# A change to a kernel

A Trainium2 kernel in raw Bass. Each change is traced through the code before it is run; then its result is given, and at the end why.

## The inputs

From the reference program:

~~~python
D_MODEL = 1024
BATCH = 1
SEQ = 512
DEPTH = 2
N_MIXERS = 2
SSM_GROUP = 16
SSM_GROUPS = D_MODEL // SSM_GROUP
SSM_STATE = 64
CONV_WIDTH = 3
FFN_HIDDEN = ((8 * D_MODEL + 3 * 256 - 1) // (3 * 256)) * 256
N_SSM_LAYERS = (DEPTH + 1) // 2
N_CONV_LAYERS = DEPTH // 2
RMS_EPS = 1e-6
DT_MIN = 1e-3
DT_MAX = 1e-1
N_ATTN_LAYERS = (DEPTH + 1) // 2
N_HGRN_LAYERS = DEPTH // 2
ATTN_HEAD_DIM = 64
ATTN_HEADS = D_MODEL // ATTN_HEAD_DIM
DILATED_PATTERNS = ((128, 1), (512, 4), (2048, 16))
N_GROUPS = len(DILATED_PATTERNS)
ROPE_THETA = 10000.0
HGRN_EXPAND = 128
HGRN_HEADS = D_MODEL // HGRN_EXPAND
HGRN_DK = HGRN_EXPAND
HGRN_DV = D_MODEL // HGRN_HEADS
HGRN_CHUNK = 64
D_FF = 4 * D_MODEL
LN_EPS = 1e-5
DEEPNORM_ALPHA = (2 * DEPTH) ** 0.25
DEEPNORM_BETA = (8 * DEPTH) ** -0.25
F32 = jnp.float32
_drawn_inputs = setup_inputs
def setup_inputs(seed=0):
    out = dict(first_inputs(seed))
    for name, value in second_inputs(seed + 1).items():
        if name != "x":
            out[name + "_2"] = value
    return out
def setup_inputs(seed=0):
    import zlib
    import numpy as np
    out = dict(_drawn_inputs(seed))
    spreads = {}
    factors = {'norm1_g': 4.498,
     'norm2_g': 6.319,
     'b_ada': 2.91,
     'ssm_a_re': 64.0,
     'ssm_a_im': 47.384,
     'ssm_log_step': 55.64,
     'ssm_b_re': 64.0,
     'ssm_b_im': 64.0,
     'ssm_c_re': 64.0,
     'ssm_c_im': 64.0,
     'final_g': 2.819,
     'hgrn_norm_g_2': 24.077,
     'lb_logits_2': 8.0}
    for name, (base, spread) in spreads.items():
        noise = np.random.default_rng([zlib.crc32(name.encode()), seed]).standard_normal(out[name].shape)
        drawn = base * np.exp(spread * noise) if base else spread * noise
        out[name] = __import__('jax').numpy.asarray(drawn.astype(out[name].dtype))
    for name, factor in factors.items():
        out[name] = (out[name] * factor).astype(out[name].dtype)
    return out
~~~

## The kernel

This version passes the check below. Parts that the changes do not touch are left out, as marked.

~~~python
import itertools
import math
from contextlib import ExitStack
import numpy as np
from concourse import mybir
from concourse.alu_op_type import AluOpType as ALU
F32 = mybir.dt.float32
F32R = mybir.dt.float32r
BF16 = mybir.dt.bfloat16
I32 = mybir.dt.int32
ACT = mybir.ActivationFunctionType
AX = mybir.AxisListType
P = 128
# ... lines 14 to 20 left out
CL = 8
NC_S5 = T // CL
# ... lines 23 to 55 left out
def half(h):
    return slice(h * H2, (h + 1) * H2)
# ... lines 58 to 61 left out
    before = 0 if n == 1 else 10 + 12 * (n - 2)
# ... lines 63 to 69 left out
    before = 0 if n == 1 else 8 + 10 * (n - 2)
# ... lines 71 to 93 left out
def build(nc, xT, xU, cT, cC, adap, adaw, bada, norms, s5a, s5bc, s5d, wstream, convw, lnp, hgn, lbl,
          rot, masks, hmask, consts, jsel, gsel, out):
    with ExitStack() as ctx:
# ... lines 97 to 99 left out
        def sb(name, shape, dt=F32, c=ctx):
            return c.enter_context(nc.sbuf_tensor(name, shape, dt))
        X = sb("X", [P, KT, T])
        cst = sb("cst", [P, 3 * P + 4])
        ident, ones_d, ones_h = cst[:, 0:P], cst[:, P:2 * P], cst[:, 2 * P:3 * P]
# ... lines 105 to 115 left out
        ada_land = [sb("ada_land" + str(i), [P, HALF], c=land) for i in range(4)]
        land.close()
        over = ExitStack()
        PT0 = []
        for h in range(2):
            sb("PT0_skip" + str(h), [P, 6 * T], c=over)
            PT0.append(sb("PT0_" + str(h), [P, 2, T], c=over))
        over.close()
        Gh = sb("Gh", [P, KT, T], F32R)
        Gl = sb("Gl", [P, KT, T], F32R)
        raw = sb("raw", [P, 2, HALF])
        PS = ctx.enter_context(nc.psum_tensor("PS", [P, 8, 512], F32))
        s5 = ExitStack()
        Et = sb("Et", [P, 2, 2, 9, 4, 16], c=s5)
        Ft = sb("Ft", [P, 2, 2, 4, 8, 16], c=s5)
        etmp = sb("etmp", [P, 2, 8, 4, 16], c=s5)
        ftmp = sb("ftmp", [P, 2, 4, 8, 16], c=s5)
        FG = sb("FG", [P, 2, 4, 8, 16], c=s5)
        Bb = sb("Bb", [P, 2, 2, 64], c=s5)
        pad = sb("pad", [P, 256], c=s5)
        AB_U = sb("AB_U", [P, 8, 16], c=s5)
        S5A = sb("S5A", [P, 3, 32], c=s5)
        prmi = sb("prmi", [P, 32], I32, c=s5)
        XU = sb("XU", [P, 64, NC_S5], c=s5)
        BC = sb("BC", [P, 4, 32, 16], c=s5)
        RHO = sb("RHO", [P, 32, NC_S5], c=s5)
        bada_s = sb("bada_s", [P, 48], c=s5)
        cs = sb("cs", [P, KT], c=s5)
        csb = sb("csb", [P, KT, 32], c=s5)
        arow = sb("arow", [P, T], c=s5)
        PH = sb("PH", [P, 7, 32], c=s5)
        SH = sb("SH", [P, 7, 32], c=s5)
        ct = sb("ct", [P, 2 * T], c=s5)
        GS = sb("GS", [P, P + 8], c=s5)
        ABg = sb("ABg", [P, 8, 16], c=s5)
        prm = sb("prm", [P, 24, 32], c=s5)
        yv = sb("yv", [P, T], c=s5)
        pad2 = sb("pad2", [P, 256], c=s5)
        CS = sb("CS", [P, 2, 32, NC_S5], c=s5)
        AP_ = sb("AP_", [P, 2, 9, 32], c=s5)
# ... lines 156 to 163 stand in the diff
        U_s = sb("U_s", [P, 4, 8, NC_S5], c=s5)
        rt = sb("rt", [P, 2, 4 * NC_S5], c=s5)
        Xin = sb("Xin", [P, 2, 4, NC_S5 + 1], c=s5)
        Yi = sb("Yi", [P, 8, 4, 16], c=s5)
        s5.close()
        ov = ExitStack()
        c_act1 = sb("c_act1", [P, D], c=ov)
        bada1 = sb("bada1", [P, 24], c=ov)
        sb("ov_skip", [P, KT * T - D - 24 - HALF], c=ov)
        adah = sb("adah", [P, 3, HALF], c=ov)
        ov.close()
        Hh = sb("Hh", [P, KT, T], F32R)
        Hl = sb("Hl", [P, KT, T], F32R)
        ws = ExitStack()
        Wh = sb("Wh", [P, 2, 2 * HALF], F32R, c=ws)
        Wl = sb("Wl", [P, 2, 2 * HALF], F32R, c=ws)
        ws.close()
        WhA, WlA, QKb = [], [], []
        for w, name in ((WhA, "WhA"), (WlA, "WlA")):
            for s in range(2):
                w.append(sb(name + str(s), [P, 8 * 384], F32R))
                QKb.append(sb(name + "_QK" + str(s), [P, 2, T]))
        tmp = sb("tmp", [P, 4, T])
        nv = sb("nv", [P, 3, T])
        mu = sb("mu", [P, T])
        SQA = nv[:, 1, :]
        at = ExitStack()
        ROT = tmp[:, 2:4, :]
        MK = sb("MK", [P, 4, 512], BF16, c=at)
        QK = sb("QK", [P, 6, T], c=at)
        V0 = sb("V0", [P, 6, P], c=at)
        V12 = sb("V12", [P, 4, 2 * P], c=at)
        QKT = ([QKb[x // 2][:, x % 2, :] for x in range(6)], [QK[:, x, :] for x in range(6)])
        swp = (mu, Rn)
        Pr = (nv[:, 0, :], sq[:, 0, :])
        PTX = (QKb[3][:, :, :], nv[:, 1:3, :])
        PT7 = (nv[:, 1, :], nv[:, 2, :])
        V0T = sq[:, 1, :]
        RK = sb("RK", [P, 10], c=at)
        at.close()
# ... lines 204 to 230 left out
        ada_pe, rho_done = sem("ada_pe"), sem("rho_done")
        x_in, js_in = sem("x_in"), sem("js_in")
        xu_in, xu2_in = sem("xu_in"), sem("xu2_in")
        late_in = sem("late_in")
        raw_in = [sem("raw_in0"), sem("raw_in1")]
        ada2_in = [sem("ada2_in0"), sem("ada2_in1")]
        ada1_in = [sem("ada1_in0"), sem("ada1_in1"), sem("ada1_in2")]
        ada2_used, c2_in, c2_act = sem("ada2_used"), sem("c2_in"), sem("c2_act")
        c1_in, c2_copy = sem("c1_in"), sem("c2_copy")
        split_h = sem("split_h")
        split_l = sem("split_l")
        acc_ready = sem("acc_ready")
        free_act = sem("free_act")
        free_dve = sem("free_dve")
        out_done = sem("out_done")
        v_ord = sem("v_ord")
        a_ord = sem("a_ord")
        nm_x = sem("nm_x")
        nm_sq = sem("nm_sq")
        nm_sa = sem("nm_sa")
        nm_mm = sem("nm_mm")
        nm_xs = sem("nm_xs")
        nm_mean = sem("nm_mean")
        nm_v = sem("nm_v")
        nm_r0 = sem("nm_r0")
        nm_t = sem("nm_t")
        nm_h = sem("nm_h")
        nm_l = sem("nm_l")
        nm_xb = sem("nm_xb")
        nm_m2, nm_ctr, nm_y = sem("nm_m2"), sem("nm_ctr"), sem("nm_y")
        acc_half = sem("acc_half")
        class Order:
            def __init__(self, eng, s):
                self.eng, self.s, self.n = eng, s, 0
            def step(self, ins):
                ins.then_inc(self.s, 1)
                self.n += 1
            def sync(self):
                self.eng.wait_ge(self.s, self.n)
            def link(self, ins):
# ... lines 271 to 277 stand in the diff
        hid_f = sem("hid_f")
        hid_h = sem("hid_h")
        hid_l = sem("hid_l")
        at_s = {n: sem("at_" + n) for n in (
            "swap",
            "qf",
            "swf",
            "qk",
            "v0t",
            "v0x",
            "v0",
            "v",
            "s",
            "max",
            "p",
            "pn",
            "pt",
            "ptc",
            "o",
            "otl",
            "rk")}
        def by_block(a, f):
            return a[:, 256 * f:256 * f + 256].rearrange("p (b r n) -> p r b n", b=4, r=2)
        def by_class2(a, f):
            return a[:, 256 * f:256 * f + 256].rearrange("p (r b n) -> p r b n", r=2, b=4)
        def w_part(w, wa, p, h, n):
            if P_ATTN <= p < P_ATTNO:
                return wa[p % 2][:, h * n:(h + 1) * n]
            return w[:, p % 2, h * HALF:h * HALF + n]
        def w_high(p, h, n):
            return w_part(Wh, WhA, p, h, n)
        def w_low(p, h, n):
            return w_part(Wl, WlA, p, h, n)
        def attn_bank(un, i):
            return (11 * un + i) % 4
        hg_s = {n: sem("hg_" + n) for n in (
            "sf",
            "f",
            "k1",
            "ln",
# ... lines 318 to 359 left out
        HID = {"A": 0, "CV": 22, "B": 30, "C": 52, "D": 84}
        @block.sync
        def _(sp):
            sp.dma_start(S5A[:, :, :], s5a).then_inc(s5a_in, 16)
            sp.dma_start(cs[:, :], cC).then_inc(c_in, 16)
            sp.dma_start(JS, jsel).then_inc(js_in, 16)
            sp.dma_start(X[:, :, :], xT).then_inc(x_in, 16)
            sp.dma_start(cst[:, 0:3 * P], consts[:, :]).then_inc(cst_in, 16)
            for a in range(2):
                sp.dma_start(raw[:, a, :], adap[a]).then_inc(raw_in[a], 16)
            sp.dma_start(BC[:, :, :, :], s5bc).then_inc(bc_in, 16)
            for i in range(4):
                sp.dma_start(ada_land[i][:, :], adap[2 + i]).then_inc(land_in[i], 16)
            for dst, src in ((NRM[:, :, :], norms), (bada_s[:, :], bada[:, 0:48]), (SD, s5d), (GS[:, :], gsel)):
                sp.dma_start(dst, src).then_inc(consts_in, 16)
            for a in range(6, N_ADA_PE):
                sp.wait_ge(ada_pe, a - 5)
                sp.dma_start(raw[:, a % 2, :], adap[a]).then_inc(raw_in[a % 2], 16)
            sp.dma_start(XU[:, 0:16, :], xU[:, 0:16, :]).then_inc(xu_in, 16)
            sp.dma_start(XU[:, 16:64, :], xU[:, 16:64, :]).then_inc(xu2_in, 16)
            for dst, src in ((LNP[:, :, :], lnp), (CW[:, :, :], convw), (HG[:, :], hgn), (LB[:, 0:2, :], lbl)):
                sp.dma_start(dst, src).then_inc(late_in, 16)
            def load(p, widths):
                for h in range(2):
                    if isinstance(p, int) and p == 0:
                        sp.wait_ge(ada_pe, N_ADA_PE - 1 + h)
                    else:
                        sp.wait_ge(split_l, 2 * p - 1 + h)
                    sp.dma_start(raw[:, h, 0:widths[h]], wstream[p][:, h * HALF:h * HALF + widths[h]]).then_inc(raw_in[h], 16)
            def load_run(first, end):
                with sp.Fori(0, end - first) as i:
                    load(first + i, half_width(first))
            def load_swiglu(first):
                load_run(first, first + 15)
                load(first + 15, half_width(first + 15))
                load(first + 16, half_width(first + 16))
            load(0, half_width(0))
            sp.wait_ge(s5_s["kz"], 1)
            for t in range(KT):
                sp.wait_ge(s5_s["kc"], t + 1)
# ... lines 400 to 406 stand in the diff
            load_run(P_CONVO, P_FFN_B)
            load_swiglu(P_FFN_B)
            load(P_ATTN, half_width(P_ATTN))
            load(P_ATTN + 1, half_width(P_ATTN + 1))
            sp.wait_ge(hid_l, HID["C"])
            for dst, src in ((ROT[:, :, :], rot[:, :, :]), (MK[:, :, :], masks[:, :, :])):
                sp.dma_start(dst, src).then_inc(late_in, 16)
            load_run(P_ATTN + 2, P_ATTNO)
            load_run(P_ATTNO, P_FFN_C + 2)
            sp.wait_ge(nm_x, tiles_done(5, 7, 1))
            for dst, src in ((HM[:, :], hmask[:, 0:64]), (RST[:, :], hmask[:, 4 * P:4 * P + T])):
                sp.dma_start(dst, src).then_inc(late_in, 16)
            load_run(P_FFN_C + 2, P_HGRN)
            load(P_HGRN, half_width(P_HGRN))
            load_run(P_HGRN + 1, P_HGRNO - 1)
            load_run(P_HGRNO - 1, N_PAIRS)
            sp.wait_ge(nm_l, normed_done(8, 7, 0))
            sp.dma_start(out[:, :, half(0)], X[:, :, half(0)]).then_inc(out_done, 16)
            for k in range(0, KT, 2):
                if k < 6:
                    sp.wait_ge(nm_l, normed_done(8, k + 1, 1))
                else:
                    sp.wait_ge(nm_y, 2)
                sp.dma_start(out[:, k:k + 2, half(1)], X[:, k:k + 2, half(1)]).then_inc(out_done, 16)
            sp.wait_ge(out_done, 16 * 5)
        @block.tensor
        def _(pe):
            mm = nc.tensor.matmul
            def norm_sums(n, h):
                ln, b, c = LN_INDEX.get(n), norm_bank(n, h), half(h)
                pe.wait_ge(nm_x, tiles_done(n, 7, h))
                if h == 0:
                    if ln is not None:
                        pe.wait_ge(nm_xs, 2 * ln + 1)
                        mm(PS[:, b + 1, c], ones_d, nv[:, 0, c], start=True, stop=True).then_inc(nm_mean, 1)
                    pe.wait_ge(nm_sa, square_adds_done(n, 7, 0))
                    mm(PS[:, b, c], ones_d, SQA[:, c], start=True, stop=True).then_inc(nm_mm, 1)
                    return
                pe.wait_ge(nm_sa, square_adds_done(n, 6, h))
                mm(PS[:, b, c], ones_d, SQA[:, c], start=True, stop=False)
# ... lines 447 to 451 left out
                mm(PS[:, b, c], ones_d, sq[:, 1, c], start=False, stop=True).then_inc(nm_mm, 1)
            pe.wait_ge(cst_in, 16)
            for k in range(KT):
                pe.wait_ge(nm_sq, k + 1)
                mm(PS[:, 7, :], ones_d, sq[:, k % 2, :], start=k == 0, stop=k == KT - 1).then_inc(nm_mm, 1)
            pe.wait_ge(s5_s["cact"], 1)
            for k in range(N_ADA_PE):
                if k == N_ADA_PE - 3:
                    pe.wait_ge(js_in, 16)
                    pe.wait_ge(s5_s["rn"], 1)
                    rr = Rn[0:1, :].rearrange("p (c j) -> p j c", j=CL)
                    for j in range(CL):
                        last = mm(PS[:, 5, 0:NC_S5], JS[:, j, :], rr[:, j, :], start=j == 0, stop=j == CL - 1)
                    last.then_inc(s5_s["ru"], 1)
                if 2 <= k < 6:
                    pe.wait_ge(land_in[k - 2], 16)
                    w = ada_land[k - 2][:, :]
                else:
                    pe.wait_ge(raw_in[k % 2], 16 if k < 2 else 32)
                    w = raw[:, k % 2, :]
                for a in range(4):
                    last = mm(PS[32 * a:32 * a + 32, 3, :], csb[:, k, :], w[:, a * T:(a + 1) * T], start=k == 0, stop=k == KT - 1, skip_group_check=True)
                last.then_inc(ada_pe, 1)
            pe.wait_ge(s5_s["row"], 1)
            for j in range(4):
                last = mm(PS[:, 4, 4 * j:4 * j + 4], arow[:, j * P:(j + 1) * P], ident.rearrange("p (a x) -> p a x", a=4)[:, :, 0], start=True, stop=True)
            last.then_inc(s5_s["col"], 1)
            def s5_transposes(t, c):
                pe.wait_ge(s5_s[("f", "f1")[c]], t + 1)
                if t or c:
                    pe.wait_ge(s5_s["ftc"], 2 * t + c)
                for i in range(4):
                    last = nc.tensor.transpose(PS[:, 1, i * P:(i + 1) * P], Ft[:, t % 2, c, i, :, :].rearrange("p j h -> p (j h)"), ident)
                last.then_inc(s5_s["tr"], 1)
            def s5_lags(t):
                b = t % 2
                pe.wait_ge(s5_s["bb"], t + 1)
                pe.wait_ge(s5_s["e"], t + 1)
                if t:
                    pe.wait_ge(s5_s["kc"], t)
# ... lines 492 to 505 stand in the diff
                for i in range(4):
                    pe.wait_ge(s5_s["u"], 8 * t + 2 * i + 2)
                    for c in range(2):
                        for e in range(2):
                            last = mm(PS[64 * e:64 * e + 64, 4, c * 256 + i * 64:c * 256 + i * 64 + 64],
                                      FT[:, c, i, 64 * e:64 * e + 64], U_s[:, t % 4, 4 * e + i, :], start=True, stop=True)
                last.then_inc(s5_s["inc"], 1)
            s5_transposes(0, 0)
            pe.wait_ge(s5_s["ab"], 1)
            mm(PS[:, 5, P:2 * P], GS[:, 0:P], ABg[:, :, :].rearrange("p g a -> p (g a)"), start=True, stop=True).then_inc(s5_s["sel"], 1)
            s5_transposes(0, 1)
            s5_increments(0)
            s5_lags(0)
            s5_transposes(1, 0)
            s5_transposes(1, 1)
            def s5_low(t):
                pe.wait_ge(s5_s["gh"], t + 1)
                if t == 0:
# ... lines 524 to 530 stand in the diff
                                  start=False, stop=True, skip_group_check=True)
                last.then_inc(s5_s["inter"], 1)
            def s5_back(t):
                pe.wait_ge(s5_s["yi"], t + 1)
                if t:
                    pe.wait_ge(s5_s["gl"], t)
                yp = PS[:, 7, :].rearrange("p (c j) -> p c j", j=CL)
                for j in range(CL):
                    for e in range(2):
                        r = slice(64 * e, 64 * e + 64)
                        last = mm(yp[r, :, j], Yi[r, j, :, :].rearrange("p g h -> p (g h)"), ident[r, 64 * e:64 * e + 64],
                                  start=j == 0, stop=True, skip_group_check=True)
                last.then_inc(s5_s["y"], 1)
            def ssm_first(k):
                pe.wait_ge(s5_s["gl"], k + 1)
                for m in range(4):
                    c0 = (k // 4) * HALF + (k % 4) * 512 + m * P
                    o = PS[:, m, :]
                    mm(o, Wh[:, 0, c0:c0 + P], Gl[:, k, :], start=k == 0, stop=False)
                    mm(o, Wl[:, 0, c0:c0 + P], Gh[:, k, :], start=False, stop=False)
                    last = mm(o, Wh[:, 0, c0:c0 + P], Gh[:, k, :], start=False, stop=k == KT - 1)
                    if k == KT - 1:
                        last.then_inc(acc_ready, 1)
            for t in range(KT):
                b = t % 2
                pe.wait_ge(s5_s["xin"], t + 1)
                pe.wait_ge(s5_s["abu"], 1)
                if t:
                    pe.wait_ge(s5_s["yi"], t)
                for i in range(4):
                    for c in range(2):
                        for e in range(2):
                            r = slice(64 * e, 64 * e + 64)
                            last = mm(PS[r, 5, i * P:(i + 1) * P], Xin[r, c, i, 0:NC_S5], Et[r, b, c, 1:9, i, :],
                                      start=i == 0 and c == 0, stop=False, skip_group_check=True)
                last.then_inc(s5_s["ie"], 1)
                if t + 1 < KT:
                    s5_increments(t + 1)
                if t:
                    s5_low(t - 1)
# ... lines 571 to 578 left out
            pe.wait_ge(s5_s["kc"], KT)
# ... lines 580 to 746 left out
            def attn_values(un, i):
                p = P_ATTN + 3 * un + 2
                attn_free(un, i)
                for r in (2 * i - 14, 2 * i - 13):
                    tk = slice(r * P, (r + 1) * P)
# ... lines 752 to 763 left out
            def attn_value_blocks(un):
                pe.wait_ge(at_s["v0t"], 2 * un + 2)
                for i, firsts in ((9, (0, 64)), (10, (32,))):
                    attn_free(un, i)
                    for w, n0 in enumerate(firsts):
                        for hf in range(2):
                            j = 2 * w + hf
                            c0 = 256 * hf + 2 * n0
                            last = nc.tensor.transpose(PS[:, attn_bank(un, i), j * P:(j + 1) * P], V0T[:, c0:c0 + P], ident)
                    last.then_inc(at_s["v0x"], 1)
            def scores(un, r):
# ... lines 775 to 785 left out
                rows = (slice(0, 64), slice(64, 128))
# ... lines 787 to 796 left out
            def transposes(un, r):
# ... lines 798 to 803 left out
                for h in range(2):
                    pe.wait_ge(at_s["pn"], 8 * un + 2 * r + h + 1)
                    for j in range(4):
                        last = nc.tensor.transpose(PS[:, b + h, j * P:(j + 1) * P], Pr[h][:, j * P:(j + 1) * P], ident)
                    last.then_inc(at_s["pt"], 1)
            def outputs(un):
# ... lines 810 to 812 left out
                for r in range(4):
                    tk = slice(r * P, (r + 1) * P)
                    for x in range(2):
                        for h in range(2):
                            e = slice(64 * h, 64 * h + 64)
                            mm(PS[e, 6, tk], V12[:, r, x * P + 64 * h:x * P + 64 * h + 64], PTX[h][:, x, tk],
                               start=r == 0 and x == 0, stop=False, skip_group_check=True)
                for w, (lo, hi) in ((0, (0, 64)), (2, (64, 96)), (1, (96, P))):
                    for hf in range(2):
                        for h in range(2):
                            e = slice(64 * h, 64 * h + 64)
                            last = mm(PS[e, 6, :].rearrange("p (r n) -> p r n", r=4)[:, :, lo:hi], V0[:, 2 * w + hf, 64 * h:64 * h + 64],
                                      PT0[h][:, hf, :].rearrange("p (r n) -> p r n", r=4)[:, :, lo:hi], start=False, stop=hf == 1, skip_group_check=True)
                last.then_inc(at_s["o"], 1)
            def outputs7(r):
# ... lines 828 to 832 left out
                def one(h, v, j, lo, hi, start=False, stop=False):
                    return mm(PS[64 * h:64 * h + 64, 7 if r == 3 else 6, r * P + lo:r * P + hi], v[:, 64 * h:64 * h + 64], PT7[h][:, j * P + lo:j * P + hi],
                              start=start, stop=stop, skip_group_check=True)
# ... lines 836 to 892 left out
            def hg_tile(part, m, bank, ks, inc=0):
# ... lines 894 to 901 left out
                if inc:
                    last.then_inc(acc_ready, inc)
            def hg_values(part, r, bank, inc=0, ks=range(KT)):
                p, w, c = part
                s = p % 2
                tk = slice(r * P, (r + 1) * P)
# ... lines 908 to 913 left out
                if inc:
                    last.then_inc(acc_ready, inc)
            def hg_transposes(un):
                pe.wait_ge(hg_s["v"], un + 1)
                for h in range(2):
                    pe.wait_ge(hg_s["ke"], 2 * un + h + 1)
                    for r in range(4):
                        last = nc.tensor.transpose(PS[:, HB[un][h] + 1, r * P:(r + 1) * P], Hke[h][:, r * P:(r + 1) * P], ident)
                    last.then_inc(hg_s["kt"], 1)
            def hg_states(un):
                for h in range(2):
# ... lines 925 to 927 left out
                    for c in range(7):
                        rows = slice(64 * (c % 2), 64 * (c % 2) + 64)
# ... lines 930 to 933 left out
            def hg_scores(un):
                for h in range(2):
                    pe.wait_ge(hg_s["kd"], 2 * un + h + 1)
                    pe.wait_ge(hg_s["qd"], 2 * un + h + 1)
                    for c in range(8):
                        rows, tk = slice(64 * (c % 2), 64 * (c % 2) + 64), slice(64 * c, 64 * c + 64)
                        last = mm(PS[rows, 2 + h, (c // 2) * 64:(c // 2) * 64 + 64], Hkd[h][:, tk], Hq[h][:, tk], start=True, stop=True)
                    last.then_inc(hg_s["a"], 1)
            def hg_out(un, h):
# ... lines 943 to 948 left out
                for r in range(4):
                    for par in range(2):
                        rows = slice(64 * par, 64 * par + 64)
                        mm(o[rows, r, :], am[rows, r, :], vh[rows, r, :], start=r == 0, stop=False, skip_group_check=True)
                for r in range(4):
                    for par in range(2):
                        rows, c = slice(64 * par, 64 * par + 64), 2 * r + par
                        if c:
                            last = mm(o[rows, r, :], Hq[h][:, c * 64:c * 64 + 64], SS[h][:, c - 1, :], start=False, stop=True, skip_group_check=True)
                last.then_inc(hg_s["o"], 1)
            def hg_turn(un, h):
                pe.wait_ge(hg_s["on"], 2 * un + h + 1)
                for r in range(4):
                    last = nc.tensor.transpose(PS[:, HO[un][h] + 1, r * P:(r + 1) * P], Hon[h][:, r * P:(r + 1) * P], ident)
# ... lines 963 to 1062 left out
            for i in range(2):
                mm(centred(i), ones_d, twice(nv[:, 0, c]), start=True, stop=False)
                mm(centred(i), ident, X[:, 4 + 2 * i:6 + 2 * i, c], start=False, stop=True).then_inc(nm_ctr, 1)
        @block.scalar
        def _(act):
            o = Order(act, a_ord)
            A = nc.scalar.activation
            def squares(n, ks, h=None):
                c = slice(0, T) if h is None else half(h)
# ... lines 1072 to 1086 left out
            def split(p, widths):
                s = p % 2
                for h in range(2):
# ... lines 1090 to 1092 left out
                    nc.scalar.copy(w_high(p, h, widths[h]), raw[:, h, 0:widths[h]]).then_inc(split_h, 1)
            def split_half(p, h):
# ... lines 1095 to 1100 left out
                nc.scalar.copy(w_high(p, h, w), raw[:, h, 0:w]).then_inc(split_h, 1)
# ... lines 1102 to 1120 left out
            def norm(n, shift=None):
# ... lines 1122 to 1124 left out
                if n == 2:
                    act.wait_ge(s5_s["mods"], 2)
# ... lines 1127 to 1131 left out
                normed(n, 0, (4, 5), shift)
                normed(n, 0, (6, 7), shift)
                if n == 8:
                    act.wait_ge(nm_mean, 2 * LN_INDEX[8] + 2)
                    A(mu[:, half(1)], PS[:, norm_bank(8, 1) + 1, half(1)], ACT.Square).then_inc(nm_m2, 1)
                rsqrt_estimate(n, 1)
                if n in SECOND:
                    split_half(SECOND[n], 0)
                normed(n, 1, range(KT - 2 if n == 8 else KT), shift)
                if n in LN_INDEX and n < 8:
                    act.wait_ge(nm_xb, 16 * (LN_INDEX[n] + 1))
            act.wait_ge(c_in, 16)
            A(csb[:, :, :], cs[:, :].rearrange("p (k o) -> p k o", o=1).broadcast_to([P, KT, 32]), ACT.Silu).then_inc(s5_s["cact"], 1)
            nc.scalar.preload_act_table(ACT.Sin)
            act.wait_ge(x_in, 16)
            squares(0, range(2))
            act.wait_ge(s5_s["prm_v"], 1)
            A(PS[:, 0, 0:224], PH[:, :, :].rearrange("p k i -> p (k i)"), ACT.Sin).then_inc(s5_s["prm_a"], 1)
            A(SH[:, :, :], PH[:, :, :], ACT.Sin, scale=0.5).then_inc(s5_s["prm_a"], 1)
            nc.scalar.preload_act_table_set("natural_log_exp_and_others")
            squares(0, range(2, KT))
            act.wait_ge(nm_v, 1)
            o.link(A(yv[:, :], PS[:, 7, :], ACT.Ln))
            o.link(A(PS[:, 5, :], yv[:, :], ACT.Exp, scale=-0.5))
            A(yv[:, :], PS[:, 5, :], ACT.Square).then_inc(nm_r0, 1)
            act.wait_ge(s5_s["prm_v"], 2)
            nc.scalar.copy(RHO[:, :, 1:], prm[:, 12, :].rearrange("p (i o) -> p i o", o=1).broadcast_to([P, 32, NC_S5 - 1])).then_inc(rho_done, 1)
            act.wait_ge(cst_in, 16)
            nc.scalar.mul(nid[:, :], ident, -1.0).then_inc(s5_s["nid"], 1)
            act.wait_ge(ada_pe, N_ADA_PE)
            nc.scalar.copy(arow[:, :], PS[:, 3, :]).then_inc(s5_s["row"], 1)
            def s5_ft(t, c):
                if t and c == 0:
                    act.wait_ge(s5_s["inc"], t)
                act.wait_ge(s5_s["tr"], 2 * t + c + 1)
                nc.scalar.copy(FT[:, c, :, :].rearrange("p i s -> p (i s)"), PS[:, 1, :]).then_inc(s5_s["ftc"], 1)
            def s5_bb(t):
                if t >= 2:
                    act.wait_ge(s5_s["kx"], t - 1)
                nc.scalar.copy(Bb[:, t % 2].rearrange("p c (i h) -> p c i h", i=4), Ft[:, t % 2, :, :, 0, :])
# ... lines 1172 to 1180 stand in the diff
                act.wait_ge(s5_s["xu"], t + 1)
                for i in range(4):
                    for g in (i, 4 + i):
                        A(U_s[:, t % 4, g, :], U_s[:, t % 4, g, :], ACT.Identity, scale=AB_U[:, g, t:t + 1], bias=AB_U[:, g, 8 + t:9 + t]).then_inc(s5_s["u"], 1)
            def s5_yi(t):
                act.wait_ge(s5_s["inter"], t + 1)
                if t:
                    act.wait_ge(s5_s["y"], t)
                nc.scalar.copy(Yi[:, :, :, :].rearrange("p j g h -> p g j h"),
                               PS[:, 5, :].rearrange("p (g j h) -> p g j h", g=4, j=8)).then_inc(s5_s["yi"], 1)
            def s5_gelu(t):
                act.wait_ge(s5_s["y"], t + 1)
                o.link(A(PS[:, 7, :], PS[:, 7, :], ACT.Gelu_apprx_tanh))
                nc.scalar.copy(Gh[:, t, :], PS[:, 7, :]).then_inc(s5_s["gh"], 1)
            def s5_gl(t):
                act.wait_ge(s5_s["lm"], t + 1)
                nc.scalar.copy(Gl[:, t, :], PS[:, 7, :]).then_inc(s5_s["gl"], 1)
            def split_first(h):
                act.wait_ge(raw_in[h], 16 * 3)
                nc.scalar.copy(w_high(0, h, HALF), raw[:, h, :]).then_inc(split_h, 1)
            def cast_second(h):
                if h == 0:
                    act.wait_ge(s5_s["xin"], KT)
                    act.wait_ge(s5_s["e"], KT)
                    act.wait_ge(s5_s["f"], KT)
                act.wait_ge(raw_in[h], 16 * 4)
                nc.scalar.copy(w_high(P_SSM + 1, h, HALF), raw[:, h, :]).then_inc(split_h, 1)
            act.wait_ge(bc_in, 16)
            s5_ft(0, 0)
            s5_ft(0, 1)
            s5_uu(0)
            s5_bb(0)
            act.wait_ge(s5_s["dbl"], 1)
            nc.scalar.copy(QPP[:, :, :, :], QP[:, :, :, 8:32]).then_inc(s5_s["qpp"], 1)
            s5_uu(1)
            s5_ft(1, 0)
            s5_k(0)
            s5_ft(1, 1)
            s5_bb(1)
            for t in range(KT):
# ... lines 1221 to 1271 left out
            act.wait_ge(s5_s["mods"], 1)
# ... lines 1273 to 1289 left out
            def up_pair(p, func, g0, nt):
# ... lines 1291 to 1299 left out
                for m in range(nt):
                    t = hc[1] + m
                    act.wait_ge(hid_f, 10 + t + 1)
                    nc.scalar.copy(Gh[:, g0 + m, :], tmp[:, t % 4, :]).then_inc(hid_h, 1)
# ... lines 1304 to 1345 left out
            for j in range(8):
# ... lines 1347 to 1355 left out
                nc.scalar.copy(Gh[:, j, :], tmp[:, 3, :]).then_inc(hid_h, 1)
# ... lines 1357 to 1366 left out
            def attn_swap(un, i):
# ... lines 1368 to 1373 left out
                for a in range(4):
                    ins = nc.scalar.copy(swp[i % 2][32 * a:32 * a + 32, :], PS[32 * (a ^ 1):32 * (a ^ 1) + 32, attn_bank(un, i), :])
# ... lines 1376 to 1381 left out
            def attn_pt(un, r):
                for h in range(2):
                    act.wait_ge(at_s["pt"], 8 * un + 2 * r + h + 1)
                    if un == 7:
                        act.wait_ge(at_s["o"], 7 + r)
                        nc.scalar.copy(PT7[h], PS[:, 4 + h, :]).then_inc(at_s["ptc"], 1)
# ... lines 1388 to 1390 left out
                    for part, c in ((PT0, 0), (PTX, 256)):
                        ins = nc.scalar.copy(part[h][:, :, r * P:(r + 1) * P], PS[:, 6 + h, c:c + 256].rearrange("p (x n) -> p x n", x=2))
                    ins.then_inc(at_s["ptc"], 1)
            def attn_v0t(un):
# ... lines 1395 to 1397 left out
                for f in range(2):
                    nc.scalar.copy(by_block(V0T, f), by_class2(PS[:, attn_bank(un, 6), :], f)).then_inc(at_s["v0t"], 1)
# ... lines 1400 to 1488 left out
            def hg_copy_values(un):
# ... lines 1490 to 1494 left out
                nc.scalar.copy(HV[:, :, :], PS[:, bank:bank + 2, :].rearrange("p b (r e) -> p (b r) e", r=2)).then_inc(hg_s["v"], 1)
            def hg_core(un, p2, p3):
                for h in range(2):
# ... lines 1498 to 1500 left out
                    nc.scalar.copy(HkT[h][:, :], PS[:, HB[un][h] + 1, :]).then_inc(hg_s["ktc"], 1)
# ... lines 1502 to 1541 left out
        def _(dve):
# ... lines 1543 to 1668 left out
            STT(Rn[:, :], yv[:, :], 1.5, PS[:, 5, :], ALU.add, ALU.mult).then_inc(s5_s["rn"], 1)
            dve.wait_ge(s5_s["rn"], 1)
# ... lines 1671 to 1680 left out
            def s5_f1(t):
# ... lines 1682 to 1687 left out
                if t >= 2:
                    dve.wait_ge(s5_s["tr"], 2 * t - 2)
# ... lines 1690 to 1694 left out
            def s5_states(t):
# ... lines 1696 to 1700 left out
                dve.wait_ge(s5_s["inc"], t + 1)
# ... lines 1702 to 1721 left out
            dve.wait_ge(s5_s["tab"], 1)
# ... lines 1723 to 1725 left out
            dve.wait_ge(s5_s["ru"], 1)
# ... lines 1727 to 1736 left out
            TT(ABg[:, :, :], PS[:, 4, 32:48].rearrange("p (o x) -> p o x", o=1).broadcast_to([P, 8, 16]),
               GS[:, P:].rearrange("p (g o) -> p g o", o=1).broadcast_to([P, 8, 16]), ALU.mult).then_inc(s5_s["ab"], 1)
            double(5, 16, 32, products=False)
            dve.wait_ge(s5_s["sel"], 1)
            V_.tensor_copy(AB_U[:, :, :].rearrange("p g a -> p (g a)"), PS[:, 5, P:2 * P]).then_inc(s5_s["abu"], 1)
# ... lines 1742 to 1774 left out
            def add_square(n, k, h=0):
                f = first_halved(n)
                c = slice(0, T) if k < f else half(h)
# ... lines 1778 to 1781 left out
            for j in range(4):
# ... lines 1783 to 1797 left out
                if j == 3:
# ... lines 1799 to 1801 left out
                    dve.sem_inc(s5_s["mods"], 1)
# ... lines 1803 to 1978 left out
            def scaled_input(add):
# ... lines 1980 to 1989 left out
                def finished(k):
                    dve.wait_ge(acc_ready, 4 * (P_ATTN - 1) + k - 3)
                    add(k, PS[:, 4 * ((P_ATTN - 1) % 2) + k - 4, :], slice(0, T)).then_inc(nm_x, 2)
                p = P_ATTN - 2
                ahead(p)
                for k in range(4):
                    dve.wait_ge(acc_ready, 4 * p + k + 1)
                    add(k, PS[:, 4 * (p % 2) + k, :], slice(0, T)).then_inc(nm_x, 1)
# ... lines 1998 to 2056 left out
            def down(p, m0, add, final=None, ln=False, fetch=True):
                if fetch:
                    ahead(p)
                for m in range(4):
                    dve.wait_ge(acc_ready, 4 * p + m + 1)
                    ins = add(m0 + m, PS[:, 4 * (p % 2) + m, :], slice(0, T))
# ... lines 2063 to 2078 left out
            def swiglu(p0, g2, n):
                p = p0
                for tiles in DFF_CHUNKS0:
# ... lines 2082 to 2094 left out
                    for d in range(2):
                        if tiles == DFF_CHUNKS0[2] and d == 1:
                            if n == 2:
# ... lines 2098 to 2101 left out
                                dve.sem_inc(s5_s["mods"], 1)
# ... lines 2103 to 2338 left out
                    hg_low(un, 1)
                    low_half(p3, 1)
            low_next(P_HGRN + 1)
            hg_gates(0)
            for un in range(3):
                hg_core(un, P_HGRN + 3 * un + 3, P_HGRN + 3 * un + 4)
                hg_gates(un + 1)
            dve.wait_ge(hg_s["qd"], 8)
            dve.sem_inc(free_dve, P_HGRNO - P_HGRN)
            hg_core(3, None, P_HGRNO + 1)
            down(P_HGRNO, 0, deepnorm(True, 32), 7, True, False)
            last_down(P_HGRNO + 1, 7, deepnorm2(True, 32))
            sq_relu(P_FFN_D, 8)
        @block.gpsimd
        def _(pool):
            g_ = nc.gpsimd
            n = [0]
            def link(ins):
                ins.then_inc(pord, 1)
                n[0] += 1
                pool.wait_ge(pord, n[0])
            pord = sem("pool_ord")
            TTg = g_.tensor_tensor
            def step(ins):
                ins.then_inc(pord, 1)
                n[0] += 1
            ar, ai = AP_[:, 0, :, :], AP_[:, 1, :, :]
            pr, lr, li = [prm[:, i, :] for i in range(24)], prm[:, 0, :], S5A[:, 1, :]
            part = etmp[:, :, :, :, :].rearrange("p c l i h -> p (c l i h)").rearrange("p (x j i) -> p x j i", x=4, i=32)
            def products4(xr, xi, yr, yi, n):
                step(TTg(part[:, 0, 0:n], xr, yr, ALU.mult))
                step(TTg(part[:, 1, 0:n], xi, yi, ALU.mult))
                step(TTg(part[:, 2, 0:n], xr, yi, ALU.mult))
                link(TTg(part[:, 3, 0:n], xi, yr, ALU.mult))
            def sums2(dr, di, n):
                step(TTg(dr, part[:, 0, 0:n], part[:, 1, 0:n], ALU.subtract))
                link(TTg(di, part[:, 2, 0:n], part[:, 3, 0:n], ALU.add))
            def rep(x, n):
                return x.rearrange("p (o i) -> p o i", o=1).broadcast_to([P, n, 32])
            def square(n):
# ... lines 2379 to 2385 stand in the diff
            step(TTg(pr[19], ai[:, 1, :], li, ALU.mult))
            step(TTg(pr[20], ai[:, 1, :], lr, ALU.mult))
            step(TTg(pr[21], pr[16], li, ALU.mult))
            squared(1)
            step(TTg(pr[18], pr[18], pr[19], ALU.add))
            step(TTg(pr[20], pr[20], pr[21], ALU.subtract))
            square(2)
            step(TTg(QP[:, 0, 0, :], pr[18], pr[17], ALU.mult))
            step(TTg(QP[:, 1, 0, :], pr[20], pr[17], ALU.mult))
            squared(2)
            square(4)
            squared(4)
            pool.sem_inc(s5_s["pw"], 1)
            step(TTg(part[:, 0, 0:7], ar[:, 1:8, :], rep(QP[:, 0, 0, :], 7), ALU.mult))
            link(TTg(part[:, 1, 0:7], ai[:, 1:8, :], rep(QP[:, 1, 0, :], 7), ALU.mult))
            link(TTg(QP[:, 0, 1:8, :], part[:, 0, 0:7], part[:, 1, 0:7], ALU.subtract))
            pool.sem_inc(s5_s["tab"], 1)
            pool.wait_ge(s5_s["tabi"], 1)
            def s5_f(t):
                b = t % 2
                if t:
                    pool.wait_ge(s5_s["f"], t)
                if t < 3:
                    link(TTg(ftmp[:, 0], qcoef(t, 0), bmat(t, 0), ALU.mult))
                link(TTg(ftmp[:, 1], qcoef(t, 1), bmat(t, 1), ALU.mult))
                if t >= 3:
                    pool.wait_ge(s5_s["f0"], t - 2)
                if t >= 2:
                    pool.wait_ge(s5_s["tr"], 2 * t - 2)
                    pool.wait_ge(s5_s["bb"], t - 1)
                TTg(Ft[:, b, 0], ftmp[:, 0] if t < 3 else FG[:, t % 2], ftmp[:, 1], ALU.subtract).then_inc(s5_s["f"], 1)
            def s5_e(t):
                b, i0 = t % 2, 4 * t
                def coef(c):
                    return AP_[:, c, 1:, i0:i0 + 4].rearrange("p j (i o) -> p j i o", o=1).broadcast_to([P, 8, 4, 16])
                def mat(m):
                    return m[:, i0:i0 + 4, :].rearrange("p (o i) h -> p o i h", o=1).broadcast_to([P, 8, 4, 16])
                cr, ci = BC[:, 2], BC[:, 3]
                if t:
                    pool.wait_ge(s5_s["e"], t)
                link(TTg(etmp[:, 0], coef(0), mat(cr), ALU.mult))
                link(TTg(etmp[:, 1], coef(1), mat(ci), ALU.mult))
                if t >= 2:
                    pool.wait_ge(s5_s["kx"], t - 1)
                    pool.wait_ge(s5_s["ie"], t - 1)
                link(TTg(Et[:, b, 0, 1:], etmp[:, 0], etmp[:, 1], ALU.subtract))
                link(TTg(etmp[:, 0], coef(0), mat(ci), ALU.mult))
                link(TTg(etmp[:, 1], coef(1), mat(cr), ALU.mult))
                TTg(Et[:, b, 1, 1:], etmp[:, 0], etmp[:, 1], ALU.add).then_inc(s5_s["e"], 1)
# ... lines 2435 to 2445 left out
            pool.wait_ge(s5_s["kx"], KT)
            pool.wait_ge(s5_s["tr"], 2 * KT)
# ... lines 2448 to 2453 left out
            for a in range(3, len(ADA2)):
# ... lines 2455 to 2458 left out
                if a == 6:
# ... lines 2460 to 2462 left out
                    g_.tensor_copy(c_act2[:, :], c_act1[:, :]).then_inc(c2_copy, 1)
# ... lines 2464 to 2468 left out
def layout(x, c, norm1_g, norm2_g, w_ada, b_ada, ssm_a_re, ssm_a_im, ssm_log_step, ssm_b_re, ssm_b_im, ssm_c_re, ssm_c_im,
# ... lines 2470 to 2479 left out
    a["xU"] = np.ascontiguousarray(x.reshape(NC_S5, CL, 64, 16)[:, ::-1].transpose(1, 3, 2, 0).reshape(P, 64, NC_S5))
# ... lines 2481 to 2609 left out
~~~

## The check

Each version is built for the chip and then run in the instruction-level simulator with its race detector on. The run must end, and the outputs must be finite and agree with the reference within bounds. A version can fail by a data race, a semaphore race, a deadlock, NaN or inf, wrong values, a read of memory that it has not written, or a refusal by the build. The simulator fills memory that was never written with NaN and refuses most reads of bytes that still belong to an earlier tile.

## Change 1, to the kernel above

~~~diff
--- before.py
+++ after.py
@@ -156,8 +156,8 @@
         QP = sb("QP", [P, 2, 8, 32], c=s5)
         nid = sb("nid", [P, P], F32R, c=s5)
         FT = sb("FT", [P, 2, 4, P], c=s5)
-        KPX = sb("KPX", [48, 8 * 240], c=s5)
-        KP = KPX[0:16, :].rearrange("p (g n) -> p g n", g=8)
+        KPX = sb("KPX", [80, 8 * 240], c=s5)
+        KP = [KPX[64 * b:64 * b + 16, :].rearrange("p (g n) -> p g n", g=8) for b in range(2)]
         SD = KPX[32:48, 0:8 * P].rearrange("p (t n) -> p t n", t=8)
         MT = sb("MT", [P, 2, 8, P], c=s5)
         JS = MT[0:1, 0, :, :]
@@ -271,7 +271,7 @@
                 self.step(ins)
                 self.sync()
         s5_s = {n: sem("s5_" + n) for n in (
-            "mods", "cact", "ab", "sel", "rn", "ru", "abu", "tab", "e", "f", "tr", "ftc", "kx", "kz", "kc", "mt", "inc",
+            "mods", "cact", "ab", "sel", "rn", "ru", "abu", "tab", "e", "f", "tr", "ftc", "kx", "kz", "kc", "mt", "mt1", "inc",
             "xin", "ie", "inter", "yi", "y", "gh", "lm", "gl", "pw", "tabi", "nid", "xu", "u", "f0", "f1", "row", "col", "bb", "dbl", "qpp", "prm_a", "prm_v", "rot1")}
         lb_diff, lb_done = sem("lb_diff"), sem("lb_done")
         hid_t = sem("hid_t")
@@ -400,7 +400,7 @@
                 if t >= 2:
                     sp.wait_ge(s5_s["inter"], t - 1)
                 for j in range(CL):
-                    sp.dma_start(MT[16 * j:16 * j + 16, t % 2, :, :], KP[:, :, 16 * j:16 * j + P]).then_inc(s5_s["mt"], 16)
+                    sp.dma_start(MT[16 * j:16 * j + 16, t % 2, :, :], KP[t % 2][:, :, 16 * j:16 * j + P]).then_inc(s5_s[("mt", "mt1")[t % 2]], 16)
             load_run(1, P_FFN_A)
             load_swiglu(P_FFN_A)
             load_run(P_CONV, P_CONVO)
@@ -492,14 +492,18 @@
                 else:
                     pe.wait_ge(consts_in, 16 * 4)
                 for c in range(2):
-                    for i in range(4):
-                        for e in range(2):
-                            r = slice(64 * e, 64 * e + 64)
-                            mm(PS[0:16, 2 + e, i * P:(i + 1) * P], Bb[r, b, c, 16 * i:16 * i + 16], Et[r, b, c, 0:8, i, :],
-                               start=c == 0 and i == 0, stop=False, skip_group_check=True)
+                    for i2 in (0, 2):
+                        for i in (i2, i2 + 1):
+                            for e in range(2):
+                                r = slice(64 * e, 64 * e + 64)
+                                q = 64 * (i % 2)
+                                mm(PS[q:q + 16, 2 + e, i * P:(i + 1) * P], Bb[r, b, c, 16 * i:16 * i + 16], Et[r, b, c, 0:8, i, :],
+                                   start=c == 0 and i < 2, stop=False, skip_group_check=True)
                 for e in range(2):
-                    last = mm(PS[0:16, 2 + e, :].rearrange("p (i n) -> p i n", i=4)[:, :, 0:16], ident[32:48, 32:48],
-                              SD[:, t, 64 * e:64 * e + 64].rearrange("p (i h) -> p i h", i=4), start=False, stop=True, skip_group_check=True)
+                    for x in range(2):
+                        o = PS[64 * x:64 * x + 16, 2 + e, :].rearrange("p (i n) -> p i n", i=4)[:, x::2, 0:16]
+                        last = mm(o, ident[32:48, 32:48], SD[:, t, 64 * e:64 * e + 64].rearrange("p (i h) -> p i h", i=4)[:, x::2, :],
+                                  start=False, stop=True, skip_group_check=True)
                 last.then_inc(s5_s["kx"], 1)
             def s5_increments(t):
                 pe.wait_ge(s5_s["ftc"], 2 * t + 2)
@@ -524,7 +528,7 @@
                     pe.wait_ge(s5_s["nid"], 1)
                 mm(PS[:, 7, :], nid[:, :], Gh[:, t, :], start=False, stop=True, skip_group_check=True).then_inc(s5_s["lm"], 1)
             def s5_chunks(t):
-                pe.wait_ge(s5_s["mt"], 16 * CL * (t + 1))
+                pe.wait_ge(s5_s[("mt", "mt1")[t % 2]], 16 * CL * (t // 2 + 1))
                 for i in range(4):
                     for e in range(2):
                         last = mm(PS[64 * e:64 * e + 64, 5, i * P:(i + 1) * P], U_s[:, t % 4, 4 * e + i, :], MT[:, t % 2, 4 * e + i, :],
@@ -1172,9 +1176,11 @@
                 nc.scalar.copy(Et[:, t % 2, :, 0, :, :], BC[:, 2:4, 4 * t:4 * t + 4, :]).then_inc(s5_s["bb"], 1)
             def s5_k(t):
                 act.wait_ge(s5_s["kx"], t + 1)
-                if t:
-                    act.wait_ge(s5_s["mt"], 16 * CL * t)
-                nc.scalar.copy(KP[:, :, 112:240], PS[0:16, 2:4, :].rearrange("p b (i n) -> p (b i) n", i=4)).then_inc(s5_s["kc"], 1)
+                if t >= 2:
+                    act.wait_ge(s5_s[("mt", "mt1")[t % 2]], 16 * CL * (t // 2))
+                for x in range(2):
+                    ins = nc.scalar.copy(KP[t % 2][:, x::2, 112:240], PS[64 * x:64 * x + 16, 2:4, :].rearrange("p b (i n) -> p (b i) n", i=4)[:, x::2, :])
+                ins.then_inc(s5_s["kc"], 1)
             def s5_uu(t):
                 if t == 0:
                     act.wait_ge(s5_s["abu"], 1)
@@ -2379,7 +2385,10 @@
                 products4(ar[:, 1:n + 1, :], ai[:, 1:n + 1, :], rep(ar[:, n, :], n), rep(ai[:, n, :], n), n)
             def squared(n):
                 sums2(ar[:, n + 1:2 * n + 1, :], ai[:, n + 1:2 * n + 1, :], n)
-            g_.memset(KP[:, :, 0:112], 0.0).then_inc(s5_s["kz"], 1)
+            for b in range(2):
+                ins = g_.memset(KP[b][:, :, 0:112], 0.0)
+            ins.then_inc(s5_s["kz"], 1)
+            pool.wait_ge(s5_s["kz"], 1)
             pool.wait_ge(s5_s["rot1"], 1)
             square(1)
             step(TTg(pr[18], pr[16], lr, ALU.mult))
~~~

### Trace

**Step 1. The hunks, in order.**
- KPX goes from 48 to 80 partitions with the same row. KP becomes a list: partitions 0:16 and 64:80. SD stays at 32:48.
- A semaphore "mt1" is added.
- The sync queue's MT copies read `KP[t % 2]` and increment "mt" or "mt1" by parity.
- `s5_lags`: odd i go to PSUM partitions 64:80 of banks 2 and 3, `start` becomes `c==0 and i<2`, and each SD product splits in two.
- `s5_chunks` waits on the semaphore of its parity.
- `s5_k`: the wait moves from t-1 to t-2, and two copies replace one.
- Pool: two memsets and a new wait on "kz".

**Step 2. Space and aliasing of KPX.** A row is 8*240*4 = 7680 bytes before and after, and an allocation with fewer partitions already reserved those bytes on all 128, so nothing moves. KP[0], SD and KP[1] lie on disjoint partitions. Counting words from the start of the s5 group, Et to prmi is 8192, XU/BC/RHO reach 16384, bada_s to pad2 20480, CS 24576, AP_/QP/nid/FT 26816. KPX is therefore 26816..28736, under `WhA0` and its QK buffer, which serve `P_ATTN` much later. Wh and Wl end at 24576, so early weight splits do not reach partitions 64:80.

**Step 3. Are all PSUM products started correctly?** In bank 2+e the order is i=0 (partition 0, columns 0:128, start), i=1 (partition 64, columns 128:256, start), i=2 (partition 0, no start), i=3 (partition 64, no start), then c=1 without start. The question is whether the start at i=1 erases the bits set by i=0. The Trainium skill's PSUM page gives the zero region on trn2 as the bank times the 32-partition quadrants written. Partition 0 is quadrant 0 and 64 is quadrant 2, so the bits of i=0 survive and c=1 adds. i=2 finds columns 256:384 clear in quadrant 0 and overwrites. The kernel's own inter-chunk matmuls use the same idea: `start=i == 0 and c == 0` for e=0 and then e=1 in bank 5. Bits that the ada matmuls left in bank 3, quadrant 2, are cleared by i=1's start, which comes after the arow copy via `pe.wait_ge(s5_s["row"], 1)`.

**Step 4. SD products.** For x=0 the output is columns i=0,2, first 16 of each, on partitions 0:16. For x=1 it is i=1,3 on 64:80. The moving operand is `[:, x::2, :]`, shape [16,2,16], matching the output. All those columns have set bits, so they add. lhsT and rhs both start at partition 32, and the output starts at 64. Is tile (32,64) legal? Row start and column start come from operand and output at 0/32/64/96, so yes; the K=64 products likewise take (0,64) and (64,64).

**Step 5. Different row tiles in one bank.** Bank 2 receives only rows 0:64 and bank 3 only rows 64:128 until the SD products, which use rows 32:48 in both. That mix existed in quadrant 0 before. In bank 3 two bank-2 SD products now stand between the last e=1 product and the first SD product, where one stood before. No closer pairing is created.

**Step 6. `s5_k` operands.** The source is `(b i)`, step 128, then `x::2`: entries b*4+i with i of parity x, on partitions 64x:64x+16. These are exactly the written columns. The destination is `KP[t % 2][:, x::2, 112:240]`, four groups per copy, so the two copies cover g=0..7 with g=4e+i, matching MT's use. A cross-partition copy on ScalarE already occurs in `attn_swap`. Only the second copy increments "kc"; ScalarE is strict FIFO and both read completed data after "kx". `s5_lags(t)` waits `kc >= t` before it rewrites banks 2 and 3, and the pre-`ssm_first` wait on KT remains.

**Step 7. Semaphore arithmetic.** Each t adds 8*16 = 128.
- t=0: mt reaches 128; `s5_chunks(0)` waits 128.
- t=1: mt1 128, wait 128.
- t=2: mt 256, wait 16*8*2 = 256.
- t=7: mt1 512, wait 512.

Can a later batch fill an earlier wait? Batch t+2 is issued only after `inter >= t+1`, which `s5_chunks(t)` increments after its own wait. So no. Batches t and t+1 can now fly together, and they have separate semaphores.

**Step 8. KP reuse.** `s5_k(2)` writes KP[0] after mt >= 128, all eight copies of t=0; `s5_k(3)` after mt1 >= 128; `s5_k(7)` after mt1 >= 384, batches 1, 3 and 5. Batch t itself follows `kc >= t+1`, so it cannot count toward that wait. For t=0,1 each buffer is fresh. The sync queue may now find "kc" already at 2 when it waits for 1; the increments come from one FIFO engine, so passing is still sound.

**Step 9. Removed order.** `s5_k(t)` no longer follows batch t-1, hence its wait on the MT copies implies `inter` one step less. MT slot reuse keeps its own `inter >= t-1`. Et and Bb reuse use "kx" and "ie". U_s has four slots; its first writer's waits are left out, so nothing further is derived there.

**Step 10. Zero pads.** Copies read 16j..16j+128, up to 240. Columns 0:112 of both buffers are memset, and the sync queue waits "kz" before its first copy. Does the second memset's increment cover the first? Each Q7 core takes instructions in turn, and completion needs all eight cores, idle ones signalling too, so both have finished. The new pool wait for 1 is met by its own preceding increment.

**Step 11. Deadlock.** s5_k(2) needs batch 0, which needs only kc 1 and kz. s5_k(3) needs batch 1, which needs kc 2. Batch 2 needs inter 1 from `s5_chunks(0)`, which needs mt 128. No cycle appears.

**Step 12. Weighing.** No fault follows from the printed lines. The riskiest access is the second `start` in the same bank, closed by the quadrant-wise zero region and `q = 64 * (i % 2)`; next is KP reuse, closed by the parity waits. The left-out uses of `inter` order are the remaining doubt. The forecast is a pass.

Verdict before the run: it passes the check (chance of passing: 86 in 100).

### Result

The version passed the check.

## Why change 1 passed

A near version failed with a data race:

~~~text
RaceCondition: Serialization hazard (Pool instruction with Q7 core 0 writing SBUF partitions 64-79 then Pool instruction with Q7 core 4 writing SBUF partitions 64-79): the earlier instruction is Pool instruction #6 and engine Pool is only synchronized with Pool instructions through #4 when the current instruction issues; two Q7 cores both reading, or both writing, the same 16 SBUF partitions at the same time can corrupt data and hang the Pool engine (seen on trn2 hardware). Make the Pool engine wait for the earlier instruction's completion before it issues the current one.
Earlier instruction:
[cut]
~~~

From that version to this one:

~~~diff
--- before.py
+++ after.py
@@ -272,5 +272,5 @@
                 self.sync()
         s5_s = {n: sem("s5_" + n) for n in (
-            "mods", "cact", "ab", "sel", "rn", "ru", "abu", "tab", "e", "f", "tr", "ftc", "kx", "kz", "kc", "mt", "inc",
+            "mods", "cact", "ab", "sel", "rn", "ru", "abu", "tab", "e", "f", "tr", "ftc", "kx", "kz", "kc", "mt", "mt1", "inc",
             "xin", "ie", "inter", "yi", "y", "gh", "lm", "gl", "pw", "tabi", "nid", "xu", "u", "f0", "f1", "row", "col", "bb", "dbl", "qpp", "prm_a", "prm_v", "rot1")}
         lb_diff, lb_done = sem("lb_diff"), sem("lb_done")
@@ -401,5 +401,5 @@
                     sp.wait_ge(s5_s["inter"], t - 1)
                 for j in range(CL):
-                    sp.dma_start(MT[16 * j:16 * j + 16, t % 2, :, :], KP[t % 2][:, :, 16 * j:16 * j + P]).then_inc(s5_s["mt"], 16)
+                    sp.dma_start(MT[16 * j:16 * j + 16, t % 2, :, :], KP[t % 2][:, :, 16 * j:16 * j + P]).then_inc(s5_s[("mt", "mt1")[t % 2]], 16)
             load_run(1, P_FFN_A)
             load_swiglu(P_FFN_A)
@@ -529,5 +529,5 @@
                 mm(PS[:, 7, :], nid[:, :], Gh[:, t, :], start=False, stop=True, skip_group_check=True).then_inc(s5_s["lm"], 1)
             def s5_chunks(t):
-                pe.wait_ge(s5_s["mt"], 16 * CL * (t + 1))
+                pe.wait_ge(s5_s[("mt", "mt1")[t % 2]], 16 * CL * (t // 2 + 1))
                 for i in range(4):
                     for e in range(2):
@@ -1178,5 +1178,5 @@
                 act.wait_ge(s5_s["kx"], t + 1)
                 if t >= 2:
-                    act.wait_ge(s5_s["mt"], 16 * CL * (t - 1))
+                    act.wait_ge(s5_s[("mt", "mt1")[t % 2]], 16 * CL * (t // 2))
                 for x in range(2):
                     ins = nc.scalar.copy(KP[t % 2][:, x::2, 112:240], PS[64 * x:64 * x + 16, 2:4, :].rearrange("p b (i n) -> p (b i) n", i=4)[:, x::2, :])
@@ -2389,4 +2389,5 @@
                 ins = g_.memset(KP[b][:, :, 0:112], 0.0)
             ins.then_inc(s5_s["kz"], 1)
+            pool.wait_ge(s5_s["kz"], 1)
             pool.wait_ge(s5_s["rot1"], 1)
             square(1)
~~~

The place where it could most easily break is the pair of Pool memsets that now zero two pads. `g_.memset(KP[b][:, :, 0:112], 0.0)` starts at partition 0 for b=0 and at partition 64 for b=1. Q7 cores count from the operand's start partition, so the second memset has core 0 writing partitions 64-79. The Pool work that follows, `square(1)`, uses full 128-partition tiles, where core 4 writes 64-79. Two different cores would then write the same 16 partitions.

The line that closes this is `pool.wait_ge(s5_s["kz"], 1)`: the second memset carries the increment, so the Pool engine holds until it has completed. The near version lacks that line, and its message names exactly this pair of cores on partitions 64-79; the earlier instruction is the second memset, the only Pool instruction printed before `square(1)` that starts at partition 64. The rule comes from the message.

`pool.wait_ge(s5_s["rot1"], 1)` does not close it, since no printed line ties "rot1" to the memset.

The near version also counted both parities on one "mt", although batches t and t+1 may fly together, so `16 * CL * (t + 1)` could be met by mixed increments. The message does not show that fault; the split into "mt" and "mt1" removes it.

On a chip. No chip run of this version is shown, and a pass in the simulator leaves that open.

The trace in hindsight. The pass was forecast, but the line that mattered was passed over. Step 10 treats "The new pool wait for 1" only as a question of deadlock ("met by its own preceding increment"); its real work is to order core 0's write of partitions 64-79 before core 4's. Step 10 also says "Each Q7 core takes instructions in turn, and completion needs all eight cores", which serves the zero pads but does not look at the next Pool instruction.

Steps 7 and 8 closed the semaphore risk correctly: 128, 256 and 512 for the chunk waits, and 128 and 384 for `s5_k`, recount. Step 3's quadrant argument recounts too. The pass settles the doubt of step 9 for the simulator, which rested on left-out lines. One step is false: step 2 puts KPX under `WhA0` and its QK buffer, used only from `P_ATTN`. Counted from the same base, `WhA0` and its QK buffer hold words 8192..12288, and words 26816..28736 lie under `nv`, `mu` and the start of `MK`. The norms use `nv` (`SQA` is `nv[:, 1, :]`), so the reuse may come earlier than the step says; partitions 0:16 and 32:48 already shared that place before the change.

To carry over. When a Pool instruction starts at a nonzero partition, map its Q7 cores from that start and check that a completion wait or an explicit drain separates it from each other Pool instruction, near or far, in which a different core touches the same 16 partitions in the same way (both reading, or both writing).
